# A change to a kernel

A Trainium2 kernel in raw Bass. Each change is traced through the code before it is run; then its result is given, and at the end why.

## The inputs

From the reference program:

~~~python
D_MODEL = 1024
BATCH = 1
SEQ = 1024
DEPTH = 2
CHUNK = 64
Q_BLOCK = 128
HEAD_DIM = 64
ROPE_THETA = 10000.0
EPS = 1e-6
N_HEADS_TOTAL = D_MODEL // HEAD_DIM
SB_HEADS = N_HEADS_TOTAL // 4
SB_WIDTH = SB_HEADS * HEAD_DIM
SW_HEADS = N_HEADS_TOTAL // 2
SW_KV_HEADS = SW_HEADS // 4
SW_WINDOW = 128
SW_WINDOW_CHUNKS = SW_WINDOW // CHUNK
SW_WIDTH = SW_HEADS * HEAD_DIM
ML_HEADS = N_HEADS_TOTAL // 4
ML_NOPE = HEAD_DIM
ML_ROPE = HEAD_DIM // 2
ML_V = HEAD_DIM
ML_Q_RANK = D_MODEL // 4
ML_KV_RANK = D_MODEL // 8
ML_WIDTH = ML_HEADS * ML_V
MIX_WIDTH = SB_WIDTH + SW_WIDTH + ML_WIDTH
D_FF = 4 * D_MODEL
IN_SB = 3 * SB_WIDTH
IN_SW = SW_WIDTH + 2 * SW_KV_HEADS * HEAD_DIM
IN_ML = ML_Q_RANK + ML_KV_RANK + ML_ROPE
IN_WIDTH = IN_SB + IN_SW + IN_ML
kernel_name = "hybrid_stickbreak_swa_mla_block"
_drawn_inputs = setup_inputs
def setup_inputs(seed: int = 0) -> dict:
    key = jax.random.key(seed)
    ks = jax.random.split(key, 16)
    def nrm(k, shape, scale):
        return jax.random.normal(k, shape, jnp.float32) * scale
    def gain(k, shape):
        return 1.0 + 0.02 * jax.random.normal(k, shape, jnp.float32)
    return {
        "x": nrm(ks[0], (BATCH, SEQ, D_MODEL), 1.0),
        "attn_norm": gain(ks[1], (DEPTH, D_MODEL)),
        "w_in": nrm(ks[2], (DEPTH, D_MODEL, IN_WIDTH), D_MODEL ** -0.5),
        "mla_q_norm": gain(ks[3], (DEPTH, ML_Q_RANK)),
        "mla_kv_norm": gain(ks[4], (DEPTH, ML_KV_RANK)),
        "w_mla_uq": nrm(ks[5], (DEPTH, ML_Q_RANK, ML_HEADS * (ML_NOPE + ML_ROPE)), ML_Q_RANK ** -0.5),
        "w_mla_ukv": nrm(ks[6], (DEPTH, ML_KV_RANK, ML_HEADS * (ML_NOPE + ML_V)), ML_KV_RANK ** -0.5),
        "sink_logits": nrm(ks[7], (DEPTH, SW_HEADS), 0.5),
        "group_norm": gain(ks[8], (DEPTH, MIX_WIDTH)),
        "w_out": nrm(ks[9], (DEPTH, MIX_WIDTH, D_MODEL), MIX_WIDTH ** -0.5),
        "mlp_norm": gain(ks[10], (DEPTH, D_MODEL)),
        "w_mlp_in": nrm(ks[11], (DEPTH, D_MODEL, D_FF), D_MODEL ** -0.5),
        "w_mlp_out": nrm(ks[12], (DEPTH, D_FF, D_MODEL), D_FF ** -0.5),
        "final_norm": gain(ks[13], (D_MODEL,)),
    }
def setup_inputs(seed=0):
    import zlib
    import numpy as np
    out = dict(_drawn_inputs(seed))
    spreads = {}
    factors = {'mla_q_norm': 8.0,
     'mla_kv_norm': 4.655,
     'sink_logits': 8.0,
     'group_norm': 3.171,
     'mlp_norm': 3.036,
     'final_norm': 2.711}
    for name, (base, spread) in spreads.items():
        noise = np.random.default_rng([zlib.crc32(name.encode()), seed]).standard_normal(out[name].shape)
        drawn = base * np.exp(spread * noise) if base else spread * noise
        out[name] = __import__('jax').numpy.asarray(drawn.astype(out[name].dtype))
    for name, factor in factors.items():
        out[name] = (out[name] * factor).astype(out[name].dtype)
    return out
~~~

## The kernel

This version passes the check below. Parts that the changes do not touch are left out, as marked.

~~~python
from contextlib import ExitStack
import concourse.bass as bass
from concourse import mybir
F32 = mybir.dt.float32
F32R = mybir.dt.float32r
BF16 = mybir.dt.bfloat16
ALU = mybir.AluOpType
ACT = mybir.ActivationFunctionType
AX_X = mybir.AxisListType.X
P = 128
D = 1024
S = 1024
DEPTH = 2
NT = S // P
NK = D // P
HALF = 512
HD = 64
EPS = 1e-6
BIG = -1e30
A_HEADS, B_HEADS, C_HEADS = 4, 8, 4
ROPE_C = 32
QK_C = HD + ROPE_C
Q_RANK, KV_RANK = 256, 128
QA, KA, VA = 0, 256, 512
QB, KB, VB = 768, 1280, 1408
CQ, CKV, KR = 1536, 1792, 1920
IN_W = 1952
OC = CQ
BLOCKS = [HALF, HALF, HALF, IN_W - 3 * HALF]
D_FF = 4096
NF = D_FF // P
NC = NF // 2
U_IN, U_OUT, U_MLP = 16, 8, 2 * NF
U_ALL = U_IN + U_OUT + U_MLP
U_M = U_IN + U_OUT
SCALE_A = HD ** -0.5
# ... lines 37 to 53 left out
    def wait_ge(self, semaphore, count, apart=None):
        if not isinstance(count, Count):
            return self.eng.wait_ge(semaphore, count)
        if self.regs is None:
            self.regs = [self.eng.alloc_register(f"{self.name}_{what}") for what in ("total", "part", "count")]
        total, part, reached = self.regs
        for n, (var, k) in enumerate(count.terms):
            self.eng.reg_mul(part if n else total, var, k)
            if n:
                self.eng.reg_add(total, total, part)
        assert count.const > 0, "a wait on a register's value is never on zero"
        self.eng.reg_add(reached, total, count.const)
        self.eng.wait_ge(semaphore, reached)
        apart = apart or self.apart
        if apart:
            self.eng.sem_inc(apart, 1)
def hybrid_trunk(nc, x_in, attn_norm, w_in, mla_q_norm, mla_kv_norm, w_mla_uq, w_mla_ukv, sink_logits,
                 group_norm, w_out, mlp_norm, w_mlp_in, w_mlp_out, final_norm,
                 ident_in, causal_in, chunk_in, rope_b_in, rope_c_in, out, depth=DEPTH):
    ctx = ExitStack()
    with ctx:
        start = (nc.sbuf_base + 127) // 128 * 128
        arena = {"at": start}
        def region(size):
            at = arena["at"]
            arena["at"] += size
            return at
        X, HT, PR, WA, RAW, CO = (region(k * 1024) for k in (32, 64, 64, 32, 8, 0))
        def place(name, shape, dt, offset):
            return nc.alloc_sbuf_tensor_at(name, shape, dt, offset=offset)
        KB_ = 1024
# ... lines 85 to 91 left out
        aT_hi = place("aT_hi", [P, 4, S], F32R, PR + 32 * KB_)
        aT_lo = place("aT_lo", [P, 4, S], F32R, PR + 48 * KB_)
        hn = place("hn", [P, 2, D], F32, PR + 48 * KB_)
# ... lines 95 to 110 left out
        qT_B = place("qT_B", [P, 4, S], F32, HT + 32 * KB_)
# ... lines 112 to 115 left out
        KPAD = HD + S
        kT_B = place("kT_B", [P, KPAD], F32, HT + 48 * KB_)
        kT_Bs = place("kT_Bs", [P, KPAD], F32, HT + 48 * KB_ + 4 * KPAD)
        v_Bs = place("v_Bs", [P, NT, P], F32, HT + 48 * KB_ + 8 * KPAD)
        qT_C = place("qT_C", [P, C_HEADS, S], F32, HT + 48 * KB_)
        def const(name, shape, dt):
# ... lines 122 to 124 left out
            at = region((size + 31) // 32 * 32)
            assert at + size <= nc.sbuf_usable_end, (name, at + size - nc.sbuf_usable_end)
            return place(name, shape, dt, at)
        gain = const("gain", [P, 1024], F32)
# ... lines 129 to 134 left out
        sink = const("sink", [P, B_HEADS], F32)
        nsink = const("nsink", [P, B_HEADS], F32)
        ms = const("ms", [P, NT], F32)
        rs = const("rs", [P, NT], F32)
# ... lines 139 to 146 left out
        def B(i):
            return bank[i // 2][:, i % 2, :]
        def pair(i):
            return bank[i][:, :, :].rearrange("p a n -> p (a n)")
        def sem(name):
            return ctx.enter_context(nc.semaphore(name))
        consts_in, masks_ready = sem("consts_in"), sem("masks_ready")
        x_loaded = [sem(f"x_loaded{t}") for t in range(NT)]
        raw_loaded = [sem("raw_loaded0"), sem("raw_loaded1")]
        gain_loaded, sink_loaded, tab_loaded, up_loaded = (sem(n) for n in (
            "gain_loaded", "sink_loaded", "tab_loaded", "up_loaded"))
        hi_split, split_done, in_used = sem("hi_split"), sem("split_done"), sem("in_used")
        sq_done, rstd_done, hn_done, norm_tr, hT_hi_done, hT_lo_done = (sem(n) for n in (
            "sq_done", "rstd_done", "hn_done", "norm_tr", "hT_hi_done", "hT_lo_done"))
        proj_done, p_act, p_dve = sem("proj_done"), sem("p_act"), sem("p_dve")
        rope_step = sem("rope_step")
        ta_tr, ta_act, ta_dve = sem("ta_tr"), sem("ta_act"), sem("ta_dve")
        tb_tr, tb_act, tb_dve, tb_fill = sem("tb_tr"), sem("tb_act"), sem("tb_dve"), sem("tb_fill")
# ... lines 165 to 167 left out
        tc_tr, tc_act, tc_dve = sem("tc_tr"), sem("tc_act"), sem("tc_dve")
        up_done, up_act, up_dve, asm_tr, asm_act, asm_dve = (sem(n) for n in (
            "up_done", "up_act", "up_dve", "asm_tr", "asm_act", "asm_dve"))
        z_done, w_done, t_done, te_act, te_dve, pv_done, o_done = (
            {g: sem(f"{n}_{g}") for g in "ABC"} for n in (
                "z_done", "w_done", "t_done", "te_act", "te_dve", "pv_done", "o_done"))
        a_step, l_done, d_done, top_done = sem("a_step"), sem("l_done"), sem("d_done"), sem("top_done")
        topc_done, es_done = sem("topc_done"), sem("es_done")
        gab_rs, gc_rs, gab_n, gc_n, oT_tr, oT_hi, oT_lo = (sem(n) for n in (
            "gab_rs", "gc_rs", "gab_n", "gc_n", "oT_tr", "oT_hi", "oT_lo"))
# ... lines 178 to 184 stand in the diff
                 "C": [(h, b) for b in range(NT) for h in range(C_HEADS)]}
        NU = {g: len(u) for g, u in units.items()}
# ... lines 187 to 190 left out
        def wait_moved(eng, g, L, u):
            half = NU[g] // 2
            if u % 2 == 0:
                eng.wait_ge(te_act[g], L * half + nth(g, u, False))
            else:
                eng.wait_ge(te_dve[g], L * half + nth(g, u, True))
# ... lines 197 to 204 stand in the diff
        slot_of += [(c % 2) * 4 + (0 if kind == "up" else 2) + f for kind, c, f in mlp_order]
        def W(slot, lo=False):
# ... lines 207 to 212 stand in the diff
                sp = Waiter(sp_engine, "sp", apart=sp_passed)
                for dst, src in ((ident[:, :], ident_in), (masks_in[:, 0, :], causal_in), (masks_in[:, 1, :], chunk_in),
                                 (rope_c[:, :, :, :], rope_c_in)):
                    sp_engine.dma_start(dst, src).then_inc(consts_in, 16)
                def land(u, L, src, width=1024, split=1):
                    if u >= 2:
                        sp.wait_ge(split_done, L * U_ALL + u - 1)
                    dst = raw[:, u % 2, 0:width]
                    if split > 1:
                        dst = dst.rearrange("p (k n) -> p k n", k=split)
                    sp_engine.dma_start(dst, src).then_inc(raw_loaded[u % 2], 16)
                def layer(L_reg, L):
# ... lines 225 to 227 left out
                    def w2(f):
                        return w_mlp_out[bass.ds(L_reg, 1), bass.ds(f * P, P), :].rearrange("a p n -> p (a n)")
# ... lines 230 to 263 left out
                    for u in (22, 23):
                        i, j = (u - 16) % 4, (u - 16) // 4
                        land(u, L, w_out_l[:, 2 * i:2 * i + 2, j * HALF:(j + 1) * HALF], 1024, 2)
                    sp.wait_ge(gab_n, (L + 1) * 2 * NT)
                    sp.wait_ge(gc_n, (L + 1) * NT)
                    load_gain(mlp_norm, 0, D)
# ... lines 270 to 280 stand in the diff
                        for k in range(2):
                            for n in range(4):
                                first = U_M + 6 + 4 * k + n
                                sp.wait_ge(split_done, L * U_ALL + 8 * i + (first - 1))
                                if n < 2:
                                    sp_engine.dma_start(raw[:, first % 2, :].rearrange("p (k n) -> p k n", k=NK),
                                                 w1(4 * i_reg + (4 + 2 * k + n))).then_inc(raw_loaded[first % 2], 16)
                                else:
                                    sp_engine.dma_start(raw[:, first % 2, :],
                                                 w2(4 * i_reg + (2 + 2 * k + n - 2))).then_inc(raw_loaded[first % 2], 16)
                    for f in range(2):
                        land(U_ALL - 2 + f, L, w2(NF - 2 + f))
                    sp.wait_ge(split_done, (L + 1) * U_ALL)
                    sp.wait_ge(msq_done, (L + 1) * 4 * NC)
                with sp_engine.Fori(0, depth) as L:
                    layer(L, Count(0, [(L, 1)]))
# ... lines 297 to 303 stand in the diff
            def _(pool_engine):
                pool = Waiter(pool_engine, "pool", apart=pool_passed)
                def unit(L, u, width=1024, used=None):
                    slot = slot_of[u]
                    if used is not None:
                        pool.wait_ge(*used)
                    pool.wait_ge(raw_loaded[u % 2], L * (8 * U_ALL) + 16 * (u // 2 + 1))
                    nc.gpsimd.tensor_copy(W(slot)[:, 0:width], raw[:, u % 2, 0:width]).then_inc(hi_split, 1)
                    pool.wait_ge(hi_split, L * U_ALL + u + 1)
# ... lines 313 to 322 left out
                def norm_roots(L, L2, first=0, last=NT):
                    for t in range(first, last):
                        pool.wait_ge(sq_done, L2 * NT + t + 1)
                        root(L, ms[:, t:t + 1], rs[:, t:t + 1], rstd_done)
                def projected(L, u):
                    j, i = u // 4, u % 4
                    return (in_used, L * 12 + 3 * j + i + 1) if i < 3 else (proj_done, L * 4 * NT + NT * (j + 1))
# ... lines 330 to 337 stand in the diff
                    pool.wait_ge(p_act, (L + 1) * 2 * NT)
                    pool.wait_ge(p_dve, (L + 1) * 2 * NT)
                    pool.wait_ge(tab_loaded, (L + 1) * 16)
                    n = 0
                    for t in range(NT):
                        for v, half, cos, sin, m1, m2 in (
# ... lines 344 to 360 left out
                            pool.wait_ge(rope_step, L * (2 * 4 * NT) + n)
# ... lines 362 to 368 left out
                    for u in range(20, 24):
                        row_end = (16 * KB_ + (u - 20 + 1) * 4 * KB_ - 1) // (4 * IN_W)
# ... lines 371 to 378 stand in the diff
                    with pool_engine.Fori(0, NC // 2 - 1) as i_reg:
                        i = Count(0, [(i_reg, 1)])
                        for m in range(8):
                            first = U_M + 6 + m
                            s, s2 = slot_of[first], first % 2
                            if m % 4 < 2:
                                pool.wait_ge(mu_done, G + 8 * i + (m - m % 4 + 2 * (m % 4 + 1)))
                            else:
                                pool.wait_ge(md_done, M + 32 * i + (16 * (m // 4) or 1))
                            pool.wait_ge(raw_loaded[s2], L * (8 * U_ALL) + 64 * i + 16 * (first // 2 + 1))
                            nc.gpsimd.tensor_copy(W(s), raw[:, s2, :]).then_inc(hi_split, 1)
                            pool.wait_ge(hi_split, L * U_ALL + 8 * i + (first + 1))
                            nc.gpsimd.tensor_tensor(W(s, True), raw[:, s2, :], W(s).bitcast(F32),
                                                    ALU.subtract).then_inc(split_done, 1)
                    for f in range(2):
                        unit(L, U_ALL - 2 + f, 1024, (md_done, M + 16 * (NC - 2)))
                    pool.wait_ge(md_done, M + 16 * (NC - 1))
# ... lines 396 to 398 left out
                with pool_engine.Fori(0, depth) as L:
                    layer(L, Count(0, [(L, 1)]))
                added[0] = 0
                norm_roots(depth, 2 * depth)
            @block.scalar
# ... lines 404 to 409 stand in the diff
                    x_ready()
                    if t >= 2:
                        act.wait_ge(norm_tr, L2 * 2 * NT + 2 * (t - 1))
                    nc.scalar.activation(hn[:, t % 2, :], x[:, t, :], ACT.Square, scale=D ** -0.5,
                                         accum_out=ms[:, t:t + 1]).then_inc(sq_done, 1)
                def hT_high(L2, t):
                    for j in range(2):
                        q = 2 * t + j
                        act.wait_ge(norm_tr, L2 * 2 * NT + q + 1)
# ... lines 419 to 427 left out
                def move_T(g, L, u):
                    act.wait_ge(t_done[g], L * NU[g] + u + 1)
                    n = key_tiles(g, u) * P
                    nc.scalar.activation(wT[:, u % 2, 0:n], pair(2)[:, 0:n], ACT.Copy).then_inc(te_act[g], 1)
                summed = [0]
                def square(L, row, t, at, width):
# ... lines 434 to 437 left out
                    nc.scalar.activation(squares[:, n % 2, 0:width], p[:, t, at:at + width], ACT.Square,
                                         scale=width ** -0.5, accum_out=gms[:, row, t:t + 1]).then_inc(squared, 1)
                def layer(L_reg, L):
# ... lines 441 to 447 stand in the diff
                            act.wait_ge(proj_done, L * 4 * NT + NT * j + t + 1)
                            nc.scalar.activation(p[:, t, j * HALF:j * HALF + BLOCKS[j]], B(t)[:, 0:BLOCKS[j]],
                                                 ACT.Copy).then_inc(p_act, 1)
                    for i in range(0, 8, 2):
                        act.wait_ge(ta_tr, L * 8 + i + 1)
                        dst = (qT_A if i < 4 else kT_A)[:, (i // 2) % 2, 0:HALF]
                        nc.scalar.activation(dst, B(i), ACT.Copy,
                                             scale=SCALE_A if i < 4 else 1.0).then_inc(ta_act, 1)
                    def softplus_part(u):
                        n = key_tiles("A", u) * P
# ... lines 458 to 464 left out
                    def stick_weights(u):
                        n = key_tiles("A", u) * P
                        act.wait_ge(d_done, L * NU["A"] + u + 1)
                        if u >= 2:
                            act.wait_ge(t_done["A"], L * NU["A"] + u - 1)
                        nc.scalar.activation(w_buf[:, u % 2, 0:n], c_buf[:, u % 2, 0:n],
                                             ACT.Exp).then_inc(w_done["A"], 1)
                    softplus_part(0)
                    for u in range(NU["A"] + 2):
                        if u >= 2 and u % 2 == 0:
                            move_T("A", L, u - 2)
                        if 1 <= u <= NU["A"]:
# ... lines 477 to 490 stand in the diff
                            act.wait_ge(t_done["B"], L * NU["B"] + u - 1)
                        nc.scalar.activation(psm[:, u, :], top[:, u % 2, :], ACT.Exp).then_inc(es_done, 1)
                        for m in range(B_HEADS):
                            last = nc.scalar.activation(w_buf[:, u % 2, m * P:(m + 1) * P],
# ... lines 495 to 497 left out
                        last.then_inc(w_done["B"], 1)
# ... lines 499 to 562 left out
                    for q in range(2 * NT):
                        t, j = q // 2, q % 2
                        act.wait_ge(oT_tr, L * 2 * NT + q + 1)
                        nc.scalar.activation(hT_hi[:, 4 * j:4 * j + 4, t * P:(t + 1) * P],
                                             B(4 + q % 4).rearrange("p (k n) -> p k n", k=4),
                                             ACT.Copy).then_inc(oT_hi, 1)
                    norm(2 * L + 1, lambda t: act.wait_ge(wadd_done, L * 2 * NT + NT + t + 1))
                    def relu(G0, first):
                        act.wait_ge(mu_done, G0 + (first + 1))
                        if first >= 2:
                            act.wait_ge(msq_done, G0 + (first - 1))
# ... lines 574 to 581 stand in the diff
                            relu(G0, first + g)
                            if g >= 1:
                                high(G0, first + g - 1)
                        high(G0, first + 3)
                    groups(L * 4 * NC, 0)
                    groups(L * 4 * NC, 4)
                    with act_engine.Fori(0, NC // 2 - 1) as i_reg:
                        i = Count(0, [(i_reg, 1)])
                        groups(L * 4 * NC + 8 * i, 8)
                        groups(L * 4 * NC + 8 * i, 12)
# ... lines 592 to 600 stand in the diff
            def _(dve_engine):
                dve = Waiter(dve_engine, "dve")
                chain = [0]
                DVE_LINKS = 2 * NU["A"] + 2 + 4 * NT + 2 * NU["C"]
                def link(ins, L):
# ... lines 606 to 616 stand in the diff
                        q = 2 * t + j
                        dve.wait_ge(hT_hi_done, L2 * 2 * NT + q + 1)
                        dst = slice(t * P, (t + 1) * P)
                        nc.vector.tensor_tensor(hT_lo[:, 4 * j:4 * j + 4, dst],
                                                B(4 + q % 4).rearrange("p (k n) -> p k n", k=4),
                                                hT_hi[:, 4 * j:4 * j + 4, dst].bitcast(F32),
                                                ALU.subtract).then_inc(hT_lo_done, 1)
# ... lines 624 to 627 left out
                def layer(L_reg, L):
# ... lines 629 to 644 left out
                    def stick_sums(u):
                        n = key_tiles("A", u) * P
                        z, e, c = pair(u % 2)[:, 0:n], e_buf[:, u % 2, 0:n], c_buf[:, u % 2, 0:n]
                        dve.wait_ge(l_done, L * NU["A"] + u + 1)
                        if u >= 2:
                            dve.wait_ge(w_done["A"], L * NU["A"] + u - 1)
                        link(nc.vector.scalar_tensor_tensor(c, z, 0.0, e, ALU.max, ALU.add), L)
                        link(nc.vector.tensor_tensor_scan(e[:, ::-1], c[:, ::-1], c[:, ::-1], 0.0,
                                                          ALU.add, ALU.bypass), L)
                        nc.vector.tensor_tensor(c, z, e, ALU.subtract).then_inc(d_done, 1)
                    def out_A(u):
                        h, b = units["A"][u]
# ... lines 657 to 685 stand in the diff
                        if u == 0:
                            link(nc.vector.memset(s[0:HD, :, 0:HD], BIG), L)
                        link(nc.vector.tensor_reduce(ntop[:, u % 2, :], s, AX_X, ALU.max, negate=True), L)
                        link(nc.vector.tensor_tensor(ntop[:, u % 2, :], ntop[:, u % 2, :], nsink[:, :], ALU.min), L)
# ... lines 690 to 796 left out
                    for m in range(2 * NT):
                        half, t = m // NT, m % NT
# ... lines 799 to 804 left out
                        if half == 1:
                            dve.wait_ge(wadd_done, L * 2 * NT + m + 1)
# ... lines 807 to 810 left out
                    def square(G0, first):
                        dve.wait_ge(relu_done, G0 + (first + 1))
                        nc.vector.scalar_tensor_tensor(B(first % 4), B(first % 4), 0.0, relu_t[:, first % 2, :],
# ... lines 814 to 823 stand in the diff
                            square(G0, first + g)
                            if g >= 1:
                                low(G0, first + g - 1)
                        low(G0, first + 3)
                    def adds(M0, first):
# ... lines 829 to 836 stand in the diff
                    groups(G, 0)
                    groups(G, 4)
                    adds(M, 0)
                    with dve_engine.Fori(0, NC // 2 - 1) as i_reg:
                        i = Count(0, [(i_reg, 1)])
                        groups(G + 8 * i, 8)
                        adds(M + 32 * i, 16)
# ... lines 844 to 851 stand in the diff
                        q = 2 * t + j
                        dve.wait_ge(oT_hi, L * 2 * NT + q + 1)
                        dst = slice(t * P, (t + 1) * P)
# ... lines 855 to 857 left out
                                                ALU.subtract).then_inc(oT_lo, 1)
                dve.wait_ge(consts_in, 4 * 16)
# ... lines 860 to 870 stand in the diff
                mm = nc.tensor.matmul
                def three(out_, a, b, first, last):
                    mm(out_, a[0], b[0], start=first, stop=False)
                    mm(out_, a[0], b[1], start=False, stop=False)
                    return mm(out_, a[1], b[0], start=False, stop=last)
                def hT(k, cols):
                    return hT_hi[:, k, cols], hT_lo[:, k, cols]
                def turn_rows(done, src, q, k0):
                    for k in range(4):
                        last = nc.tensor.transpose(B(4 + q % 4)[:, k * P:(k + 1) * P], src(k0 + k), ident[:, :])
                    last.then_inc(done, 1)
                def norm_turn(L2, t):
                    pe.wait_ge(hn_done, L2 * NT + t + 1)
                    for j in range(2):
                        q = 2 * t + j
                        if q >= 4:
# ... lines 887 to 915 stand in the diff
                        at = (QA if i < 4 else KA) + ((i // 2) % 2) * P
                        for tt in range(4):
                            t = 4 * (i % 2) + tt
                            last = nc.tensor.transpose(B(i)[:, tt * P:(tt + 1) * P], p[:, t, at:at + P], ident[:, :])
                        last.then_inc(ta_tr, 1)
                    def scores(g, u):
                        h, b = units[g][u]
                        z = pair(u % 2)
                        if g == "B":
                            for m in range(B_HEADS):
                                r = (m % 2) * HD
                                kT = kT_B if m % 2 == m // 4 else kT_Bs
                                for half in range(2):
                                    q0 = b * P + half * HD
                                    last = mm(z[half * HD:(half + 1) * HD, b_cols(m):b_cols(m) + P],
# ... lines 931 to 948 left out
                    def turn_weights(g, L, u):
# ... lines 950 to 952 left out
                        for kb in range(key_tiles(g, u)):
                            last = nc.tensor.transpose(pair(2)[:, kb * P:(kb + 1) * P],
                                                       w_buf[:, u % 2, kb * P:(kb + 1) * P], ident[:, :])
                        last.then_inc(t_done[g], 1)
                    def weigh_values(g, L, u):
# ... lines 958 to 962 left out
                        if g == "B":
                            for m in range(B_HEADS):
                                v0 = (m // 4) * HD
                                for half in range(2):
                                    v = (p[:, b, VB + v0:VB + v0 + HD] if half else v_Bs[:, b, v0:v0 + HD])
                                    c0 = b_cols(m) + half * HD
                                    last = mm(o[half * HD:(half + 1) * HD, m * HD:(m + 1) * HD],
                                              wT[:, u % 2, c0:c0 + HD], v, start=True, stop=True)
                        else:
                            for kb in range(b + 1):
                                last = mm(o[:, 0:HD], wT[:, u % 2, kb * P:(kb + 1) * P],
# ... lines 974 to 990 left out
                    pe.wait_ge(ta_act, (L + 1) * 4)
                    pe.wait_ge(ta_dve, (L + 1) * 4)
# ... lines 993 to 1003 stand in the diff
                                                       ident[:, :])
                        last.then_inc(tb_tr, 1)
                    pe.wait_ge(tb_act, (L + 1) * 6)
                    pe.wait_ge(tb_dve, (L + 1) * 4)
                    pe.wait_ge(tb_fill, (L + 1) * 9, apart=pe_passed)
                    attend("B", (w_done["B"],))
                    pe.wait_ge(tc_n, (L + 1) * 2 * NT)
                    for i in range(6):
                        at = CQ + (i // 2) * P
                        for tt in range(4):
                            t = 4 * (i % 2) + tt
                            last = nc.tensor.transpose(B(i)[:, tt * P:(tt + 1) * P], p[:, t, at:at + P], ident[:, :])
# ... lines 1016 to 1019 left out
                    for t in range(NT + 1):
                        if t < NT:
# ... lines 1022 to 1026 left out
                            for k in range(2):
                                last = mm(B(b0)[:, 0:C_HEADS * QK_C], cqT[:, k, tok], w_uq[k][:, :],
# ... lines 1029 to 1031 left out
                        if t >= 1:
# ... lines 1033 to 1038 left out
                            for a in range(2):
                                for h in range(C_HEADS):
                                    last = nc.tensor.transpose(B(4 + a)[0:QK_C, h * P:(h + 1) * P],
# ... lines 1042 to 1061 left out
                    for m in range(2 * NT):
                        half, t = m // NT, m % NT
# ... lines 1064 to 1067 left out
                        if m >= 4:
                            pe.wait_ge(wadd_done, L * 2 * NT + m - 3)
                        for k in range(NK):
                            u = U_IN + 4 * half + k // 2
                            if t == 0 and k % 2 == 0:
                                pe.wait_ge(split_done, L * U_ALL + u + 1)
                            s = slot_of[u]
                            wcol = slice((k % 2) * HALF, (k % 2 + 1) * HALF)
                            last = three(B(m % 4), hT(k, slice(t * P, (t + 1) * P)),
                                         (W(s)[:, wcol], W(s, True)[:, wcol]), k == 0, k == NK - 1)
# ... lines 1078 to 1093 stand in the diff
                                last = three(B(g), (W(s)[:, wc], W(s, True)[:, wc]),
                                             hT(k, slice(half * HALF, (half + 1) * HALF)), k == 0, k == NK - 1)
                            last.then_inc(mu_done, 1)
                    def down(M0, first, c_parity, G0, gfirst, U0, ufirst):
                        pe.wait_ge(mlo_done, G0 + (gfirst + 4))
                        pe.wait_ge(split_done, U0 + (ufirst + 2))
# ... lines 1100 to 1106 stand in the diff
                                tok = slice(t * P, (t + 1) * P)
                                cols = slice(half * HALF, (half + 1) * HALF)
                                last = three(B(4 + m % 4), (aT_hi[:, a, tok], aT_lo[:, a, tok]),
                                             (W(s)[:, cols], W(s, True)[:, cols]), f == 0, f == 1)
# ... lines 1111 to 1118 stand in the diff
                        for k in range(2):
                            up(Gi, 8 + 4 * k, k, Ui, U_M + 6 + 4 * k)
                            down(Mi, 16 * (k + 1), 1 - k, Gi, 4 * (k + 1), Ui, U_M + 8 + 4 * k)
                    down(M, 16 * (NC - 1), 1, G, 4 * (NC - 1), U, U_ALL - 2)
# ... lines 1123 to 1128 left out
def shape_constants():
    import numpy as np
    at = np.arange(P)
# ... lines 1132 to 1155 left out
~~~

## The check

Each version is built for the chip and then run in the instruction-level simulator with its race detector on. The run must end, and the outputs must be finite and agree with the reference within bounds. A version can fail by a data race, a semaphore race, a deadlock, NaN or inf, wrong values, a read of memory that it has not written, or a refusal by the build. The simulator fills memory that was never written with NaN and refuses most reads of bytes that still belong to an earlier tile.

## Change 1, to the kernel above

~~~diff
--- before.py
+++ after.py
@@ -178,7 +178,6 @@
         wo_done, wadd_done = sem("wo_done"), sem("wadd_done")
         mu_done, relu_done, msq_done, mhi_done, mlo_done, md_done, madd_done = (sem(n) for n in (
             "mu_done", "relu_done", "msq_done", "mhi_done", "mlo_done", "md_done", "madd_done"))
-        layer_ready = sem("layer_ready")
         dve_chain, stored = sem("dve_chain"), [sem("stored0"), sem("stored1")]
         units = {"A": [(h, b) for h in range(A_HEADS) for b in range(NT)],
                  "B": [(None, t) for t in range(NT)],
@@ -197,8 +196,8 @@
         def b_cols(h):
             return (h % 2) * HALF + (h // 2) * P
         slot_of = [u % 4 for u in range(U_IN)] + list(range(U_OUT))
-        mlp_order = [("up", 0, 0), ("up", 0, 1)]
-        for c in range(NC):
+        mlp_order = [(kind, c, f) for kind, c in (("up", 0), ("down", 0), ("up", 1)) for f in range(2)]
+        for c in range(1, NC):
             if c + 1 < NC:
                 mlp_order += [("up", c + 1, 0), ("up", c + 1, 1)]
             mlp_order += [("down", c, 0), ("down", c, 1)]
@@ -207,6 +206,9 @@
             return (ws_lo if lo else ws_hi)[slot // 4][:, slot % 4, :]
         SQ_LATENT, SQ_A, SQ_B, SQ_ALL = 2 * NT, 3 * NT, 4 * NT, 5 * NT
         GROUPS = ((QA, 256, 0), (QB, 512, 256), (OC, 256, 768))
+        def aT(part, group):
+            parity, g = (group // 4) % 2, group % 4
+            return part[:, 2 * parity + g % 2, (g // 2) * HALF:(g // 2 + 1) * HALF]
         with nc.Block() as block:
             @block.sync
             def _(sp_engine):
@@ -270,11 +272,11 @@
                     v = U_M
                     def land_w1(v, f):
                         land(v, L, w1(f), 1024, NK)
-                    for c, f in ((0, 0), (0, 1), (1, 0), (1, 1)):
-                        land_w1(v, 2 * c + f)
-                        v += 1
-                    for f in range(2):
-                        land(v, L, w2(f))
+                    for kind, c, f in mlp_order[:6]:
+                        if kind == "up":
+                            land_w1(v, 2 * c + f)
+                        else:
+                            land(v, L, w2(2 * c + f))
                         v += 1
                     with sp_engine.Fori(0, NC // 2 - 1) as i_reg:
                         i = Count(0, [(i_reg, 1)])
@@ -297,7 +299,7 @@
                 sp_engine.dma_start(gain[:, 0:D], final_norm.partition_broadcast(P)).then_inc(gain_loaded, 16)
                 for t in range(NT):
                     sp.wait_ge(hn_done, 2 * depth * NT + t + 1)
-                    sp_engine.dma_start(out[0, t * P:(t + 1) * P, :], hn[:, t % 2, :]).then_inc(stored[t % 2], 16)
+                    sp_engine.dma_start(out[0, t * P:(t + 1) * P, :], x[:, t, :]).then_inc(stored[t % 2], 16)
                 for b in range(2):
                     sp.wait_ge(stored[b], 8 * NT)
             @block.gpsimd
@@ -330,8 +332,10 @@
                 def layer(L_reg, L):
                     added[0] = 0
                     for u in range(U_IN):
-                        if u in (2, 3):
-                            norm_roots(L, 2 * L, 4 * (u - 2), 4 * (u - 1))
+                        if u == 3:
+                            norm_roots(L, 2 * L, 0, 2)
+                        if u == 4:
+                            norm_roots(L, 2 * L, 2, NT)
                         unit(L, u, 2 * BLOCKS[u // 4], projected(L, u - 4) if u >= 4 else None)
                     for u in range(16, 20):
                         unit(L, u, 1024, projected(L, u - 4))
@@ -371,8 +375,10 @@
                         pool.wait_ge(oT_tr, L * 2 * NT + 2 * (row_end + 1))
                         unit(L, u)
                     for v in range(6):
-                        if v == 2:
-                            norm_roots(L, 2 * L + 1)
+                        if v < 4:
+                            norm_roots(L, 2 * L + 1, v, v + 1)
+                        elif v == 4:
+                            norm_roots(L, 2 * L + 1, v, NT)
                         unit(L, U_M + v, 1024,
                              (wo_done, L * 2 * NT + NT * (1 if slot_of[U_M + v] < 4 else 2)))
                     G, M = L * 4 * NC, L * 16 * NC
@@ -404,6 +410,10 @@
             def _(act_engine):
                 act = Waiter(act_engine, "act")
                 for t in range(NT):
+                    if t == 2:
+                        act.wait_ge(raw_loaded[1], 16)
+                    if t == 4:
+                        act.wait_ge(raw_loaded[0], 32)
                     act_engine.dma_start(x[:, t, :], x_in[0, t * P:(t + 1) * P, :]).then_inc(x_loaded[t], 16)
                 nc.scalar.preload_act_table_set("natural_log_exp_and_others")
                 def norm_row(L2, t, x_ready):
@@ -441,7 +451,7 @@
                     summed[0] = 0
                     def x_ready(t):
                         act.wait_ge(x_loaded[t], 16)
-                        act.wait_ge(layer_ready, L + 1)
+                        act.wait_ge(madd_done, L * 16 * NC + (2 * t + 2))
                     norm(2 * L, x_ready)
                     for j in range(4):
                         for t in range(0, NT, 2):
@@ -477,14 +487,14 @@
                             stick_weights(u - 1)
                         if u + 1 < NU["A"]:
                             softplus_part(u + 1)
-                    for i in range(0, 8, 2):
+                    for i in range(2):
                         act.wait_ge(tb_tr, L * 10 + i + 1)
-                        nc.scalar.activation(qT_B[:, i // 2, 0:HALF], B(i), ACT.Copy,
-                                             scale=SCALE_A).then_inc(tb_act, 1)
-                    for i in range(2):
-                        act.wait_ge(tb_tr, L * 10 + 9 + i)
                         at = HD + i * HALF
                         nc.scalar.activation(kT_B[:, at:at + HALF], B(i), ACT.Copy).then_inc(tb_act, 1)
+                    for i in range(2, 10, 2):
+                        act.wait_ge(tb_tr, L * 10 + i + 1)
+                        nc.scalar.activation(qT_B[:, i // 2 - 1, 0:HALF], B(i % 8), ACT.Copy,
+                                             scale=SCALE_A).then_inc(tb_act, 1)
                     def window_weights(u):
                         act.wait_ge(top_done, L * NT + u + 1)
                         if u >= 2:
@@ -574,8 +584,7 @@
                         nc.scalar.activation(relu_t[:, first % 2, :], B(first % 4), ACT.Relu).then_inc(relu_done, 1)
                     def high(G0, first):
                         act.wait_ge(msq_done, G0 + (first + 1))
-                        s = first % 8
-                        nc.scalar.activation(aT_hi[:, s // 2, (s % 2) * HALF:(s % 2 + 1) * HALF], B(first % 4),
+                        nc.scalar.activation(aT(aT_hi, first), B(first % 4),
                                              ACT.Copy).then_inc(mhi_done, 1)
                     def groups(G0, first):
                         for g in range(4):
@@ -592,9 +601,9 @@
                 with act_engine.Fori(0, depth) as L:
                     layer(L, Count(0, [(L, 1)]))
                 for t in range(NT):
-                    act.wait_ge(madd_done, depth * 16 * NC)
+                    act.wait_ge(madd_done, depth * 16 * NC + 2 * t + 2)
                     if t >= 2:
-                        act.wait_ge(stored[t % 2], 16 * (t // 2))
+                        act.wait_ge(sq_done, 2 * depth * NT + t - 1)
                     nc.scalar.activation(hn[:, t % 2, :], x[:, t, :], ACT.Square, scale=D ** -0.5,
                                          accum_out=ms[:, t:t + 1]).then_inc(sq_done, 1)
             @block.vector
@@ -606,11 +615,11 @@
                     chain[0] += 1
                     ins.then_inc(dve_chain, 1)
                     dve.wait_ge(dve_chain, L * DVE_LINKS + chain[0])
-                def norm_row(L2, t, gains):
+                def norm_row(L2, t, gains, into=None):
                     dve.wait_ge(rstd_done, L2 * NT + t + 1)
                     if t == 0:
                         dve.wait_ge(gain_loaded, gains)
-                    nc.vector.scalar_tensor_tensor(hn[:, t % 2, :], x[:, t, :], rs[:, t:t + 1], gain[:, 0:D],
+                    nc.vector.scalar_tensor_tensor(hn[:, t % 2, :] if into is None else into, x[:, t, :], rs[:, t:t + 1], gain[:, 0:D],
                                                    ALU.mult, ALU.mult).then_inc(hn_done, 1)
                 def hT_low(L2, t):
                     for j in range(2):
@@ -657,29 +666,33 @@
                         dve.wait_ge(pv_done["A"], L * NU["A"] + u + 1)
                         nc.vector.tensor_copy(p[:, b, QA + h * HD:QA + (h + 1) * HD],
                                               B(6 + u % 2)[:, 0:HD]).then_inc(o_done["A"], 1)
+                    def fill_B():
+                        dve.wait_ge(rope_step, (L + 1) * 8 * NT)
+                        nc.vector.memset(kT_B[:, 0:HD], 0.0).then_inc(tb_fill, 1)
+                        nc.vector.memset(kT_Bs[:, 0:HD], 0.0).then_inc(tb_fill, 1)
+                        nc.vector.memset(v_Bs[0:HD, 0, :], 0.0).then_inc(tb_fill, 1)
+                        nc.vector.tensor_copy(v_Bs[0:HD, 1:NT, :], p[HD:P, 0:NT - 1, VB:VB + P]).then_inc(tb_fill, 1)
+                        nc.vector.tensor_copy(v_Bs[HD:P, :, :], p[0:HD, :, VB:VB + P]).then_inc(tb_fill, 1)
+                        dve.wait_ge(sink_loaded, L * 32 + 32)
+                        link(nc.vector.tensor_scalar(nsink[:, :], sink[:, :], -1.0, None, ALU.mult), L)
                     for u in range(NU["A"] + 3):
+                        if u == NU["A"] - 6:
+                            fill_B()
                         if 2 <= u < NU["A"] + 2 and u % 2 == 1:
                             move_T("A", L, u - 2)
                         if u >= 3:
                             out_A(u - 3)
                         if u < NU["A"]:
                             stick_sums(u)
-                    for i in range(1, 8, 2):
-                        dve.wait_ge(tb_tr, L * 10 + i + 1)
-                        nc.vector.tensor_scalar(qT_B[:, i // 2, HALF:S], B(i), SCALE_A, None,
-                                                ALU.mult).then_inc(tb_dve, 1)
-                    nc.vector.memset(kT_B[:, 0:HD], 0.0).then_inc(tb_fill, 1)
-                    nc.vector.memset(kT_Bs[:, 0:HD], 0.0).then_inc(tb_fill, 1)
-                    nc.vector.memset(v_Bs[0:HD, 0, :], 0.0).then_inc(tb_fill, 1)
-                    nc.vector.tensor_copy(v_Bs[0:HD, 1:NT, :], p[HD:P, 0:NT - 1, VB:VB + P]).then_inc(tb_fill, 1)
-                    nc.vector.tensor_copy(v_Bs[HD:P, :, :], p[0:HD, :, VB:VB + P]).then_inc(tb_fill, 1)
                     for i in range(2):
                         dve.wait_ge(tb_act, L * 6 + 5 + i)
                         at = HD + i * HALF
                         nc.vector.tensor_copy(kT_Bs[0:HD, at:at + HALF], B(i)[HD:P, :]).then_inc(tb_fill, 1)
                         nc.vector.tensor_copy(kT_Bs[HD:P, at:at + HALF], B(i)[0:HD, :]).then_inc(tb_fill, 1)
-                    dve.wait_ge(sink_loaded, L * 32 + 32)
-                    link(nc.vector.tensor_scalar(nsink[:, :], sink[:, :], -1.0, None, ALU.mult), L)
+                    for i in range(3, 10, 2):
+                        dve.wait_ge(tb_tr, L * 10 + i + 1)
+                        nc.vector.tensor_scalar(qT_B[:, i // 2 - 1, HALF:S], B(i % 8), SCALE_A, None,
+                                                ALU.mult).then_inc(tb_dve, 1)
                     def window_top(u):
                         s = pair(u % 2).rearrange("p (h n) -> p h n", h=B_HEADS)
                         dve.wait_ge(z_done["B"], L * NU["B"] + u + 1)
@@ -814,10 +827,8 @@
                                                        ALU.max, ALU.mult).then_inc(msq_done, 1)
                     def low(G0, first):
                         dve.wait_ge(mhi_done, G0 + (first + 1))
-                        s = first % 8
-                        at = slice((s % 2) * HALF, (s % 2 + 1) * HALF)
-                        nc.vector.tensor_tensor(aT_lo[:, s // 2, at], B(first % 4),
-                                                aT_hi[:, s // 2, at].bitcast(F32),
+                        nc.vector.tensor_tensor(aT(aT_lo, first), B(first % 4),
+                                                aT(aT_hi, first).bitcast(F32),
                                                 ALU.subtract).then_inc(mlo_done, 1)
                     def groups(G0, first):
                         for g in range(4):
@@ -829,8 +840,7 @@
                         for m in range(16):
                             t, half = m // 2, m % 2
                             dve.wait_ge(md_done, M0 + (first + m + 1))
-                            if first:
-                                dve.wait_ge(madd_done, M0 + (first + m - 15))
+                            dve.wait_ge(madd_done, M0 + (first + m + 1))
                             xs = x[:, t, half * HALF:(half + 1) * HALF]
                             nc.vector.tensor_tensor(xs, B(4 + m % 4), xs, ALU.add).then_inc(madd_done, 1)
                     G, M = L * 4 * NC, L * 16 * NC
@@ -844,8 +854,6 @@
                         groups(G + 8 * i, 12)
                         adds(M + 32 * i, 32)
                     adds(M, 16 * (NC - 1))
-                    dve.wait_ge(madd_done, M + 16 * NC)
-                    dve_engine.sem_inc(layer_ready, 1)
                     assert chain[0] == DVE_LINKS, chain[0]
                 def oT_low(L, t):
                     for j in range(2):
@@ -860,11 +868,11 @@
                 nc.vector.tensor_copy(identb[:, :], ident[:, :]).then_inc(masks_ready, 1)
                 nc.vector.tensor_copy(causal[:, :], masks_in[:, 0, :]).then_inc(masks_ready, 1)
                 nc.vector.tensor_copy(chunk[:, :], masks_in[:, 1, :]).then_inc(masks_ready, 1)
-                dve_engine.sem_inc(layer_ready, 1)
+                dve_engine.sem_inc(madd_done, 16)
                 with dve_engine.Fori(0, depth) as L:
                     layer(L, Count(0, [(L, 1)]))
                 for t in range(NT):
-                    norm_row(2 * depth, t, depth * 80 + 16)
+                    norm_row(2 * depth, t, depth * 80 + 16, x[:, t, :])
             @block.tensor
             def _(pe_engine):
                 pe = Waiter(pe_engine, "pe")
@@ -887,29 +895,37 @@
                             pe.wait_ge(hT_lo_done, L2 * 2 * NT + q - 3)
                         turn_rows(norm_tr, lambda k: hn[:, t % 2, k * P:(k + 1) * P], q, 4 * j)
                 def layer(L_reg, L):
-                    pe.wait_ge(layer_ready, L + 1)
-                    for t in range(NT):
-                        norm_turn(2 * L, t)
-                    for j in range(4):
+                    def project(j, i, t):
+                        n, s = BLOCKS[j], slot_of[4 * j + i]
+                        for kk in range(2):
+                            k = 2 * i + kk
+                            wcol = slice(kk * n, (kk + 1) * n)
+                            last = three(B(t)[:, 0:n], hT(k, slice(t * P, (t + 1) * P)),
+                                         (W(s)[:, wcol], W(s, True)[:, wcol]), k == 0, k == NK - 1)
+                        if i == 3:
+                            last.then_inc(proj_done, 1)
+                        elif t == NT - 1:
+                            last.then_inc(in_used, 1)
+                    pe.wait_ge(madd_done, L * 16 * NC + 16)
+                    for t in range(NT // 2):
+                        norm_turn(2 * L, 2 * t)
+                        norm_turn(2 * L, 2 * t + 1)
+                        pe.wait_ge(hT_lo_done, 2 * L * 2 * NT + 2 * (t + 1))
                         for i in range(4):
-                            u = 4 * j + i
-                            pe.wait_ge(split_done, L * U_ALL + u + 1)
+                            if t == 0:
+                                pe.wait_ge(split_done, L * U_ALL + i + 1)
+                            project(0, i, t)
+                    pe.wait_ge(hT_lo_done, 2 * L * 2 * NT + 2 * NT)
+                    for i in range(4):
+                        for t in range(NT // 2, NT):
+                            project(0, i, t)
+                    for j in range(1, 4):
+                        for i in range(4):
+                            pe.wait_ge(split_done, L * U_ALL + 4 * j + i + 1)
                             for t in range(NT):
-                                if u == 0:
-                                    pe.wait_ge(hT_lo_done, 2 * L * 2 * NT + (2 * (t + 1) if t < 4 else 2 * NT))
-                                if i == 0 and j > 0:
+                                if i == 0:
                                     pe.wait_ge(p_dve if t % 2 else p_act, L * 16 + 4 * (j - 1) + t // 2 + 1)
-                                for kk in range(2):
-                                    k = 2 * i + kk
-                                    n = BLOCKS[j]
-                                    wcol = slice(kk * n, (kk + 1) * n)
-                                    s = slot_of[u]
-                                    last = three(B(t)[:, 0:n], hT(k, slice(t * P, (t + 1) * P)),
-                                                 (W(s)[:, wcol], W(s, True)[:, wcol]), k == 0, k == NK - 1)
-                                if i == 3:
-                                    last.then_inc(proj_done, 1)
-                            if i < 3:
-                                last.then_inc(in_used, 1)
+                                project(j, i, t)
                     pe.wait_ge(p_act, (L + 1) * 16)
                     pe.wait_ge(p_dve, (L + 1) * 16)
                     for i in range(8):
@@ -993,11 +1009,12 @@
                     attend("A", (d_done,))
                     pe.wait_ge(rope_step, (L + 1) * 8 * NT)
                     for i in range(10):
-                        at = QB + (i // 2) * P
+                        at = QB + (i // 2 - 1) * P if i >= 2 else KB
                         if i == 6:
                             pe.wait_ge(o_done["A"], (L + 1) * NU["A"])
                         if i >= 8:
-                            pe.wait_ge(tb_act if i == 8 else tb_dve, L * (6 if i == 8 else 4) + 1)
+                            pe.wait_ge(tb_act, L * 6 + i - 7)
+                            pe.wait_ge(tb_fill, L * 9 + 5 + 2 * (i - 7))
                         for tt in range(4):
                             t = 4 * (i % 2) + tt
                             last = nc.tensor.transpose(B(i % 8)[:, tt * P:(tt + 1) * P], p[:, t, at:at + P],
@@ -1078,16 +1095,18 @@
                         last.then_inc(wo_done, 1)
                         if half == 1 and t >= 1:
                             norm_turn(2 * L + 1, t - 1)
-                    norm_turn(2 * L + 1, NT - 1)
                     def up(G0, first, c_parity, U0, ufirst):
                         for g in range(4):
-                            f, half = g // 2, g % 2
-                            if g % 2 == 0:
+                            f, half = g % 2, g // 2
+                            if half == 0:
                                 pe.wait_ge(split_done, U0 + (ufirst + f + 1))
                             if first:
                                 pe.wait_ge(mlo_done, G0 + (first + g - 3))
                             else:
-                                pe.wait_ge(hT_lo_done, (2 * L + 1) * 2 * NT + (NT if g == 0 else 2 * NT))
+                                pe.wait_ge(wadd_done, L * 2 * NT + (2 * NT - 3 + g))
+                                if g == 2:
+                                    norm_turn(2 * L + 1, NT - 1)
+                                pe.wait_ge(hT_lo_done, (2 * L + 1) * 2 * NT + NT * (half + 1))
                             s = 4 * c_parity + f
                             for k in range(NK):
                                 wc = slice(k * P, (k + 1) * P)
@@ -1100,7 +1119,7 @@
                         for m in range(16):
                             t, half = m // 2, m % 2
                             if first or m >= 4:
-                                pe.wait_ge(madd_done, M0 + (first + m - 3))
+                                pe.wait_ge(madd_done, M0 + (first + m + 13))
                             for f in range(2):
                                 s = 4 * c_parity + 2 + f
                                 a = 2 * c_parity + f
@@ -1111,8 +1130,8 @@
                             last.then_inc(md_done, 1)
                     G, M, U = L * 4 * NC, L * 16 * NC, L * U_ALL
                     up(G, 0, 0, U, U_M)
-                    up(G, 4, 1, U, U_M + 2)
-                    down(M, 0, 0, G, 0, U, U_M + 4)
+                    up(G, 4, 1, U, U_M + 4)
+                    down(M, 0, 0, G, 0, U, U_M + 2)
                     with pe_engine.Fori(0, NC // 2 - 1) as i_reg:
                         i = Count(0, [(i_reg, 1)])
                         Gi, Mi, Ui = G + 8 * i, M + 32 * i, U + 8 * i
~~~

### Trace

1. Hunks in order.
 - `layer_ready` removed. `mlp_order` now begins up0, down0, up1. New helper `aT`: index `2*parity + g%2`, half `g//2`.
 - SP: first six landings follow `mlp_order`; final stores read `x`.
 - Pool: `norm_roots` placed at u=3 and 4, and at v=0..4.
 - ACT: x loads paced by `raw_loaded`; `x_ready` and the final norm wait on `madd_done`; B-head key moves come before query moves; `high` writes `aT(...)`.
 - DVE: `norm_row` takes `into`; `fill_B` moves into the A loop; key fills precede query moves; `low` uses `aT`; `adds` waits are shifted; `sem_inc(madd_done, 16)` is added.
 - PE: projection split by `project`; layer start waits on `madd_done`; B transposes reordered; `up` swaps `f` and `half` and takes `norm_turn(NT-1)` inside; `down` waits `+13`; first `up`/`down` unit bases change.

2. Bias of `madd_done`. The semaphore starts at 16, so after n adds it is 16+n. `adds` waits for `M0 + (first + m + 1)`, which is adds completed through index first+m-16, the same x tile one chunk earlier. At layer 0, first=0, m=0 it waits for 1, met by 16. `down` waits for `first + m + 13`, hence first+m-3 completed adds, which covers the add that read bank 4+m%4 four steps before. `x_ready` for layer 1, t=0 waits for 512+2, thus 498 adds: 496 from the first 31 chunks and the two halves of tile 0 from the last. The count closes.

3. Does ACT's early norm overwrite `aT_lo`, since `hn` sits at `PR + 48 * KB_` as `aT_lo` does? `hn` is 8 KiB, so it covers `aT_lo[:, 0:2, :]`, the parity-0 part. The last chunk, 31, is parity 1 and reads a=2,3. Its first adds follow `md_done` for chunk 31, which on the PE comes after all chunk 30 matmuls (the Trainium skill states that matmuls start and complete in program order). Closed.

4. Start of a layer. Pool splits units 0, 1, 2, then waits for `sq_done` 1 and 2, then splits unit 3. ACT tiles 0 and 1 need no `norm_tr`. PE turns tiles 0 and 1, and `project(0, i, 0)` needs split 4, available before `norm_roots(2, NT)`. The x loads at t=2 and t=4 need unit 1 and unit 2 landed; unit 2 lands after `split_done` 1, which needs no x. No cycle. `proj_done` rises for t=0..3 then 4..7, in order; `in_used` is raised at t=7 for i=0,1,2. Banks 4 to 7 are reused after `hT_lo_done` 2*NT. Closed.

5. B transposes. ACT now moves keys first, while DVE still waits `tb_act, L * 6 + 5 + i`. Does this cycle? In layer 0, i=0 needs `tb_act` 5: keys 0 and 1, then queries from transposes 2, 4, 6. PE issues those without `tb_fill`. DVE then gives fill 7, PE runs transpose 8 (needs `tb_act` 1, `tb_fill` 7), ACT reaches 6, DVE i=1 gives fill 9, PE runs transpose 9. It is slow but moves. Bank 0 is rewritten only after ACT's key move and both DVE copies from it.
 `fill_B` writes `kT_B`, `kT_Bs`, `v_Bs` during A attention; the placements that could share HT + 48 KiB are left out, so that hazard cannot be settled.

6. Order of MLP weights. The first six units are up0 (slots 0,1), down0 (2,3), up1 (4,5). PE bases `U_M`, `U_M + 4`, `U_M + 2` agree. From index 6 on, the order up2, down1, up3, down2 is as before, so the Fori slots are unchanged.

7. The swapped loop in `up`. Before, group g used `f = g // 2`: groups 0,1 read weight f0 and groups 2,3 read f1. Now `f, half = g % 2, g // 2`, with `s = 4 * c_parity + f`: f0 is read by g=0 and g=2, f1 by g=1 and g=3. Every group reads W(s) hi and lo and raises `mu_done` by 1. So f0's slot is free after three groups of its chunk, not two.
 The Pool releases are not touched by the diff: `pool.wait_ge(mu_done, G + 8 * i + (m - m % 4 + 2 * (m % 4 + 1)))`. For m=0 this gives 2; for m=1, 4; for m=4, 6; for m=5, 8.
 With i=0, m=0: unit U_M+6 is up2 f0, slot 0, held by up0 f0. The Pool passes at `mu_done` 2, when g=0 and g=1 are complete, and runs `tensor_copy(W(s), raw[:, s2, :])` on slot 0. PE g=2 still reads slot 0. Needed is 3.
 With m=4: up3 f0 goes to slot 4, held by up1 f0, whose groups are 4 to 7; its last reader is group 6, so 7 is needed and 6 is waited for.
 For i=1, m=0: up4 f0 replaces up2 f0 (groups 8 to 11); 11 is needed, 10 is given. The last trip, i=14, has the same gap of one.

8. Does anything else order that copy after g=2? The Pool's other wait before it is `raw_loaded[s2]`, raised by an SP DMA that waits only on `split_done`, the Pool's own progress. `norm_roots(2L+1, 4, NT)` ends at `sq_done` 8, which on ACT needs `norm_tr` for tile 5 and `wadd_done`, both before `up`. The md waits of m=2,3 come later in the Pool's order. PE g=2 at first=0 waits for `wadd_done`, the tile-7 turn and `hT_lo_done`; none of these involves the Pool's write. Nothing orders the read before the write. The subtraction into W(s, True) follows with the same gap.
 The f1 slots are sound: m=1 waits for 4, after g=3.

9. Remaining MLP places. At first=0, `up` waits `wadd_done` 13+g, exactly the adds that read banks 0 to 3 for m=12..15. `norm_turn(7)` at g=2 needs `hn_done` 8, whose root comes at v=4 without PE `up`. DVE `low(1)`, which overwrites `hn[:, 1]`, waits for `mhi_done`, raised by ACT after its tile-7 `hT_high` waited for `norm_tr`. The group layout of `aT` matches `down`'s `a = 2 * c_parity + f` and token half. Final `x` is written in place after `rstd_done`, stored after `hn_done`, and the last `stored` waits equal the full totals.

10. Weighing. The counts of `madd_done`, the startup, and the key transposes close. The fault of step 7 stands in every chunk: a Pool write to weight slot f0 and a PE read of the same bytes in group 2 have no order between them. The race detector is expected to report it at the first MLP loop trip of layer 0, ahead of any wrong value. The unseen placement of `fill_B` would, if it failed, also be a data race.

Verdict before the run: it fails with a data race (chance of passing: 4 in 100).

### Result

The version failed with a data race.

~~~text
RaceCondition: Single-core race (core 0)
READ(wsa_hi_53) without proper synchronization with prior op WRITE(wsa_hi_53) which is Pool instruction #183, but this READ is only synchronized with Pool instructions through #178.
Prior Instruction I-1514 :  PL TensorCopy out=[dt.float32r@wsa_hi_53_set:[[4096, 128], [1, 1024]]] in=[dt.float32@raw_60_set:[[2048, 128], [1, 1024]]]  update:S[hi_split]++1
Current Instruction I-11197 :  PE Matmult wait:S[hT_lo_done]>=R[PE_pe_count] out=[dt.float32@bank1_set:[[1024, 128], [1, 512]]] in=[dt.float32r@hT_hi_50_set+512:[[8192, 128], [1, 512]], dt.float32r@wsa_hi_53_set:[[4096, 128], [1, 128]]] start_tensor_calc=True stop_tensor_calc=False tile_size=(128, 128) tile_position=(0, 0) 
~~~

## Trying a fix

Step 7 found this. Pool #183 is up2 f0's `tensor_copy` into slot 0 from raw half 0; the read is group 2 of `up(G, 0, ...)`, into B(2). Its synchronization reaches only Pool #178. The loop must wait for `m + 3`: 3, 4, 7, 8.

~~~diff
--- before.py
+++ after.py
@@ -389,5 +389,5 @@
                             s, s2 = slot_of[first], first % 2
                             if m % 4 < 2:
-                                pool.wait_ge(mu_done, G + 8 * i + (m - m % 4 + 2 * (m % 4 + 1)))
+                                pool.wait_ge(mu_done, G + 8 * i + (m + 3))
                             else:
                                 pool.wait_ge(md_done, M + 32 * i + (16 * (m // 4) or 1))
~~~

The new count passes only after the last group that reads each slot, in every trip. Groups 2 and 6 need no unit that the Pool lands after these waits, so no cycle follows. The `md_done` waits already match the down slots. The run got through layer 0's B attention, which speaks for `fill_B`. What remains is a fault later in the MLP or in layer 1 that the first one hid. Chance of passing: 88 in 100.

The patched version passed the check.

The pass confirms that one more `mu_done` at m=0 closes the race; the patched version was not run on a chip. The patch cures the fault and keeps the whole change, giving up only an overlap that was unsafe. The cause's "must wait for `m + 3`: 3, 4, 7, 8" is too strong: at m=4 the `md_done` wait of m=2 already put Pool behind group 6, so 7 there adds no order.

## Why change 1 failed

A slot may be rewritten once its last reader has finished; unless another wait already covers that reader, the count that releases the slot has to reach its group. The rule is the code's counts plus the Trainium skill: its overview says engines run in parallel, ordered only by semaphores. Before the change, `f = g // 2` made group 1 the last reader of f0, so 2 was right. A chip could compute group 2 of up0 with up2's weights (not run).

The trace in hindsight. The forecast before the run was right. Step 7 decided it, at m=0.

False: step 2, "512+2", "498 adds", "496" and "31 chunks": NC is 16, so 256+2, 242 adds, 240 and 15 chunks. Step 3, "chunk 31" and "chunk 30": 15 and 14. Step 7, "The last trip, i=14": `NC // 2 - 1` is 7, so i=6. Step 7, "so 7 is needed": at m=4, Pool has already waited at m=2 for `md_done` 1, and PE issues `down` after all of up1; only m=0 is open. Step 8, "both before `up`": `wadd_done` 16 is not; group 0 waits for 13. Step 10, "in every chunk": only even chunks 0 to 12.

Step 5's `fill_B` doubt rested on left-out lines; the patched version's pass shows no fault there in the simulator.

To carry over. When a loop's index split is swapped, so that a buffer's last reader moves to a later iteration, recount every release on another engine that counts those iterations, and check which other waits already cover each one.
